# Transformer layer: two gated feed-forward blocks around attention and state-space mixing

A Trainium2 kernel in Tile, and a series of changes to it. Each change is traced through the code, then its result is given.

The kernel runs one layer on eight token tiles of 128 rows: a first gated feed-forward block, a mixing block with attention and a state-space part, and a second gated feed-forward block, with the residual kept in DRAM in `x_d`. Most float32 matmuls are done as three float32r products by `mm3`, after `split` has written a high part on `act` and a low part on `dve` or `pool`. Most SBUF tiles come from the pool `slots` and PSUM tiles from the pool `banks`, both with `bufs=1`, so two tiles of one tag cannot be live together. Rotations such as `o_rot`, `mb` and `tr_rot` choose the tags, and `Stream` and `Weights` load and convert weights ahead of use. The tile framework derives semaphore waits from the recorded accesses and passes a slot on only after every access of its tile.

## The inputs

The reference program's inputs, by name, type and shape:

~~~text
x: float32 [1, 1024, 1024]
c: float32 [1, 1024]
w_ada: float32 [1, 1024, 9216]
b_ada: float32 [1, 9216]
g_pre_ff1: float32 [1, 1024]
g_post_ff1: float32 [1, 1024]
w1_gate: float32 [1, 1024, 2816]
w1_up: float32 [1, 1024, 2816]
w1_down: float32 [1, 2816, 1024]
g_pre_mix: float32 [1, 1024]
g_post_mix: float32 [1, 1024]
w_in: float32 [1, 1024, 1280]
attn_sinks: float32 [1, 8]
ssm_a_re: float32 [1, 32, 64]
ssm_a_im: float32 [1, 32, 64]
ssm_log_step: float32 [1, 32]
ssm_b_re: float32 [1, 32, 64, 16]
ssm_b_im: float32 [1, 32, 64, 16]
ssm_c_re: float32 [1, 32, 16, 64]
ssm_c_im: float32 [1, 32, 16, 64]
ssm_d: float32 [1, 512]
ssm_w_glu: float32 [1, 512, 512]
ssm_b_glu: float32 [1, 512]
g_attn_out: float32 [1, 512]
g_ssm_out: float32 [1, 512]
w_out: float32 [1, 1024, 1024]
g_pre_ff2: float32 [1, 1024]
g_post_ff2: float32 [1, 1024]
w2_gate: float32 [1, 1024, 2816]
w2_up: float32 [1, 1024, 2816]
w2_down: float32 [1, 2816, 1024]
~~~

## The kernel

This version passes the check below. Parts that the changes do not touch are left out, as marked.

~~~python
from contextlib import ExitStack
import numpy as np
import concourse.bass as bass
import concourse.tile as tile
from concourse import mybir
from concourse.masks import make_identity
from concourse._compat import with_exitstack
F32 = mybir.dt.float32
F32R = mybir.dt.float32r
I32 = mybir.dt.int32
AF = mybir.ActivationFunctionType
ALU = mybir.AluOpType
MUL, ADD, SUB, MAX, MIN = ALU.mult, ALU.add, ALU.subtract, ALU.max, ALU.min
P = 128
D = 1024
NK = 8
NT = 8
FF = 2816
NF = FF // P
EPS = 1e-6
NH = 8
BIG = 12582912.0
NEG = -1.0e30
@with_exitstack
def tile_layer(ctx: ExitStack, tc: tile.TileContext, a: dict, out: bass.AP, stage: str = "all"):
    nc = tc.nc
    pe, act, dve, pool, sp = nc.tensor, nc.scalar, nc.vector, nc.gpsimd, nc.sync
    cp = ctx.enter_context(tc.tile_pool(name="consts", bufs=1))
    sb = ctx.enter_context(tc.tile_pool(name="slots", bufs=1))
    sm = ctx.enter_context(tc.tile_pool(name="small", bufs=4))
    ps = ctx.enter_context(tc.tile_pool(name="banks", bufs=1, space=bass.MemoryType.PSUM))
    dr = ctx.enter_context(tc.tile_pool(name="dram", bufs=1, space=bass.MemoryType.DRAM))
    uid = [0]
    def slot(tag, shape, dt=F32):
        uid[0] += 1
        return sb.tile([P] + list(shape), dt, tag=tag, name=f"{tag}_{uid[0]}")
    def bank(tag, shape=(512,)):
        uid[0] += 1
        return ps.tile([P] + list(shape), F32, tag=tag, name=f"{tag}_{uid[0]}")
    def small(n, name):
        uid[0] += 1
        return sm.tile([P, n], F32, tag=f"s_{name}_{n}", name=f"s{uid[0]}")
    class Rot:
        def __init__(self, *tags):
            self.tags, self.i = tags, 0
        def __call__(self):
            t = self.tags[self.i % len(self.tags)]
            self.i += 1
            return t
    def names(c, *idx):
        return tuple(f"{c}{i}" for i in idx)
    def split(hi, lo, src, eng=dve):
        act.copy(hi, src)
        eng.tensor_tensor(lo, src, hi.bitcast(F32), op=SUB)
    def mm3(psum, wh, wl, xh, xl, first, last):
        pe.matmul(psum, wh, xh, start=first, stop=False)
        pe.matmul(psum, wh, xl, start=False, stop=False)
        pe.matmul(psum, wl, xh, start=False, stop=last)
    tr_rot = Rot("b6", "b7")
    o_rot = Rot(*names("h", *range(8)))
    ident = cp.tile([P, P], F32, name="ident")
    make_identity(nc, ident)
    ones = cp.tile([P, 2], F32, name="ones")
    pool.memset(ones, 1.0)
    cols = cp.tile([P, 136], F32, name="cols")
    modc = cp.tile([P, 72], F32, name="modc")
    gsc = cp.tile([P, 3, 8], F32, name="gsc")
    ggc = cp.tile([P, 3, 8], F32, name="ggc")
    r8 = cp.tile([P, 16], F32, name="r8")
    rstd_a, rstd_s, ss_a = (cp.tile([P, 8], F32, name=x) for x in ("rstd_a", "rstd_s", "ss_a"))
    sink = cp.tile([P, NH], F32, name="sink")
    crow = slot("c0", [D])
    sp.dma_start(crow, a["c"].partition_broadcast(P))
    act.activation(crow, crow, AF.Silu)
# ... lines 75 to 78 left out
    x_d = [a["x"], dr.tile([NT, P, D], F32, name="x1_d"), dr.tile([NT, P, D], F32, name="x2_d"), out]
    row_d = dr.tile([3, D], F32, name="row_d")
    e_d = dr.tile([4, P, 4, 2, P], F32, name="e_d")
    f_d = dr.tile([4, P, 2, 4, P], F32, name="f_d")
    tw_d = dr.tile([4, P, 2, 512], F32, name="tw_d")
    kp_d = dr.tile([512, 240], F32, name="kp_d")
    g_ds = [dr.tile([NF // 2, 7, P, 512], F32, name=f"g_d{i}") for i in range(2)]
    def rsqrt(v, n):
        s, y = small(n, "rss"), small(n, "rsy")
        act.activation(s, v, AF.Sqrt)
        dve.reciprocal(y, s)
        dve.scalar_tensor_tensor(s, y, -0.5, y, op0=MUL, op1=MUL)
        dve.tensor_tensor(s, s, v, op=MUL)
        dve.scalar_tensor_tensor(y, s, 1.5, y, op0=ADD, op1=MUL)
        return y
    def rstd_of(ss, n, count):
        v = small(n, "rsv")
        dve.tensor_scalar(v, ss, 1.0 / count, EPS, op0=MUL, op1=ADD)
        return rsqrt(v, n)
    def row_rstd(src, junk):
        ss = small(1, "ss")
        act.activation(junk, src, AF.Square, accum_out=ss)
        return rstd_of(ss, 1, D)
    def ada_load(j, tag):
        w = slot(tag, [D])
        sp.dma_start(w, a["w_ada"][j])
        return w
    def ada_block(j, w):
        return dve.tensor_tensor_reduce(w, w, crow, 1.0, b_ada[:, j : j + 1], MUL, ADD, modc[:, j : j + 1])
    def ada_late(j, w):
        pool.tensor_tensor(w, w, crow, op=MUL)
        return lambda: act.activation(w, w, AF.Identity, accum_out=modc[:, j : j + 1])
    def mod(v):
        return modc[:, 8 * v : 8 * v + 8]
    def gate_row(n, v, half):
        g = ggc[:, n, :]
        if half:
            dve.scalar_tensor_tensor(g, mod(v), 0.5, gains[:, 2 * n + 1, :], op0=MUL, op1=MUL)
        else:
            dve.tensor_tensor(g, mod(v), gains[:, 2 * n + 1, :], op=MUL)
        pool.dma_start(row_d[n].rearrange("(k p) -> p k", p=P), g)
    def scale_cols(n, v, ks=slice(0, 8)):
        dve.scalar_tensor_tensor(gsc[:, n, ks], mod(v)[:, ks], 1.0, gains[:, 2 * n, ks], op0=ADD, op1=MUL)
    def load_row(n, tag):
        r = slot(tag, [D])
        sp.dma_start(r, row_d[n].partition_broadcast(P))
        return r
    def turned(xs, b, scale=None):
        pt = bank(tr_rot(), [4, P])
        for kk in range(4):
            k = 4 * b + kk
            xk = xs[:, k * P : (k + 1) * P]
            if scale is None:
                pe.transpose(pt[:, kk, :], xk, ident)
            else:
                pe.matmul(pt[:, kk, :], xk, scale, start=True, stop=True)
        return pt
    def to_hf(t, xs, hf, *ns, scale=None):
        for b, n in enumerate(ns):
            pt = turned(xs, b, scale)
            for kk in range(4):
                k = 4 * b + kk
                dst = hf[k][:, t * P : (t + 1) * P]
                if n is None and b == 0:
                    act.copy(dst, pt[:, kk, :])
                elif n is None:
                    dve.tensor_copy(dst, pt[:, kk, :])
                elif b == 0:
                    act.activation(
                        dst, pt[:, kk, :], AF.Identity, scale=gsc[:, n, k : k + 1], bias=mod(3 * n)[:, k : k + 1]
                    )
                else:
                    dve.tensor_scalar(
                        dst, pt[:, kk, :], gsc[:, n, k : k + 1], mod(3 * n)[:, k : k + 1], op0=MUL, op1=ADD
                    )
    def by_j(x, c, n):
        return x.rearrange("p (j c) -> p j c", j=8)[:, :, c : c + n]
    def to_mix(t, xs, stage, b, i):
        pt = turned(xs, b)
        for kk in range(4):
            k = 4 * b + kk
            dst, src = by_j(stage[k], 16 * i, 16), pt[:, kk, :].rearrange("p (j l) -> p j l", j=8)
            scale, shift = gsc[:, 1, k : k + 1], mod(3)[:, k : k + 1]
            if b == 0:
                act.activation(dst, src, AF.Identity, scale=scale, bias=shift)
            else:
                dve.tensor_scalar(dst, src, scale, shift, op0=MUL, op1=ADD)
    def split_mix(ts, stage, hm, ks):
        for k in ks:
            split(*(by_j(x[k], 16 * ts[0], 16 * len(ts)) for x in hm), by_j(stage[k], 0, 16 * len(ts)))
    def epilogue(n, t, f, grow, x_tag, j_tag, g_tag, normed, eng=dve):
        xt, junk, g = slot(x_tag, [D]), slot(j_tag, [D]), slot(g_tag, [D])
        sp.dma_start(xt, x_d[n][t])
        r = row_rstd(f, junk)
        eng.tensor_tensor(g, f, grow, op=MUL)
        dve.scalar_tensor_tensor(xt, g, r[:, 0:1], xt, op0=MUL, op1=ADD)
        sp.dma_start(x_d[n + 1][t], xt)
        if normed:
            r = row_rstd(xt, f)
            act.activation(f, xt, AF.Identity, scale=r[:, 0:1])
    def epilogue_half(n, t, f, grow, x_tag, j_tag, g_tag, normed):
        xt, junk, g = slot(x_tag, [D]), slot(j_tag, [D]), slot(g_tag, [D])
        sp.dma_start(xt, x_d[n][t])
        halves = slice(0, 512), slice(512, D)
        ss = small(2, "ssh")
        lo, hi = halves
        act.activation(junk[:, hi], f[:, hi], AF.Square, accum_out=ss[:, 1:2])
        pool.tensor_tensor(g[:, hi], f[:, hi], grow[:, hi], op=MUL)
        dve.tensor_scalar(ss[:, 1:2], ss[:, 1:2], 1.0 / D, EPS, op0=MUL, op1=ADD)
        def finish():
            act.activation(junk[:, lo], f[:, lo], AF.Square, accum_out=ss[:, 0:1])
            dve.tensor_tensor(g[:, lo], f[:, lo], grow[:, lo], op=MUL)
            v = small(1, "ssv")
            dve.scalar_tensor_tensor(v, ss[:, 0:1], 1.0 / D, ss[:, 1:2], op0=MUL, op1=ADD)
            r = rsqrt(v, 1)
            if normed:
                dve.scalar_tensor_tensor(xt, g, r[:, 0:1], xt, op0=MUL, op1=ADD)
                sp.dma_start(x_d[n + 1][t], xt)
                r = row_rstd(xt, f)
                act.activation(f, xt, AF.Identity, scale=r[:, 0:1])
            else:
                for h, eng in zip(halves, (sp, act)):
                    dve.scalar_tensor_tensor(xt[:, h], g[:, h], r[:, 0:1], xt[:, h], op0=MUL, op1=ADD)
                    eng.dma_start(x_d[n + 1][t][:, h], xt[:, h])
        return finish
    class Weights:
        ORDER = ("1", "6", "2", "5", "7", "3", "4")
        def __init__(self, w, first_tags, eng):
            self.w, self.first_tags, self.eng = w, first_tags, eng
            self.seq = [(u, m) for u in range(2, NF) for m in self.ORDER]
            self.raw, self.state, self.ops, self.n = {}, {}, {}, 0
            self.r_rot = Rot(*names("r", 0, 1, 2, 3))
            self.w_rot = Rot(*names("w", 0, 1, 2, 3))
            self.t_rot = Rot("t0", "t1")
        def load(self, u, c):
            if u >= NF or (u, c) in self.raw:
                return
            r = slot(self.r_rot(), [2, 512])
            sp.dma_start(r, self.w[u // 2, u % 2, c])
            self.raw[u, c] = r
            self.state.setdefault(u, {})
        def first(self, c):
            for u in range(2):
                self.load(u, c)
                for f in range(2):
                    op = slot(self.w_rot() if c == 0 else self.first_tags[2 * u + f], [2, 512], F32R)
                    split(op[:, 0], op[:, 1], self.raw[u, c][:, f], self.eng if c == 0 else dve)
                    self.ops[u, f, c] = op
        def conv(self, upto):
            while self.n < min(upto, len(self.seq)):
                u, m = self.seq[self.n]
                for i in range(2):
                    self.load(u, i)
                r0, r1, st = self.raw[u, 0], self.raw[u, 1], self.state[u]
                b11, b12, b21, b22 = r0[:, 0], r0[:, 1], r1[:, 0], r1[:, 1]
                if m == "6":
                    dve.tensor_tensor(b11, b12, b11, op=SUB)
                    st["t2"] = slot(self.t_rot(), [512])
                    dve.tensor_tensor(st["t2"], b22, b11, op=SUB)
                if m == "7":
                    dve.tensor_tensor(b12, b22, b12, op=SUB)
                if m == "4":
                    dve.tensor_tensor(st["t2"], b21, st["t2"], op=SUB)
                src = {"1": b11, "6": st.get("t2"), "2": b21, "5": b11, "7": b12, "3": b22, "4": st.get("t2")}[m]
                op = slot(self.w_rot(), [2, 512], F32R)
                split(op[:, 0], op[:, 1], src)
                self.ops[u, m] = op
                self.n += 1
                if m == "4":
                    for i in range(2):
                        self.load(u + 2, i)
    A_OF = {"1": "a11", "2": "a12", "3": "s4", "4": "a22", "5": "s1", "6": "s2", "7": "s3"}
    class GateUp:
        def __init__(self, n, wt, hf, slots, eng):
            self.g_d, self.wt, self.hf, self.slots, self.eng = g_ds[n // 2], wt, hf, slots, eng
            self.pb_rot = Rot(*names("b", 0, 1, 2, 3, 4, 5))
            self.A, self.pb, self.st = {}, {}, {}
        def q(self, r, c, k):
            return self.hf[4 * c + k][:, 512 * r : 512 * r + 512]
        def put(self, name, k, src):
            o = slot(self.slots[name][k], [2, 512], F32R)
            split(o[:, 0], o[:, 1], src, self.eng if name == "a12" and k % 2 else dve)
            self.A.setdefault(name, []).append(o)
        def block(self, r, c, k):
            self.put(f"a{r + 1}{c + 1}", k, self.q(r, c, k))
        def s12(self):
            q = self.q
            for k in range(4):
                dve.tensor_tensor(q(1, 1, k), q(1, 0, k), q(1, 1, k), op=ADD)
                self.put("s1", k, q(1, 1, k))
                pool.tensor_tensor(q(1, 0, k), q(0, 0, k), q(1, 0, k), op=SUB)
            for k in range(4):
                dve.tensor_tensor(q(1, 1, k), q(1, 1, k), q(0, 0, k), op=SUB)
                self.put("s2", k, q(1, 1, k))
                pool.tensor_tensor(q(0, 1, k), q(0, 1, k), q(1, 1, k), op=SUB)
        def s34(self):
            for k in range(4):
                self.put("s3", k, self.q(1, 0, k))
            for k in range(4):
                self.put("s4", k, self.q(0, 1, k))
        def first(self, r, c, between=None):
            for k in range(4):
                x = self.A[f"a{r + 1}{c + 1}"][k]
                for u in range(2):
                    for f in range(2):
                        if c == 0 and k == 0:
                            self.pb[r, u, f] = bank(f"b{4 * r + 2 * u + f}")
                        w = self.wt.ops[u, f, c][:, :, k * P : (k + 1) * P]
                        mm3(self.pb[r, u, f], w[:, 0], w[:, 1], x[:, 0], x[:, 1], c == 0 and k == 0, c == 1 and k == 3)
                if between:
                    between(k)
        def first_done(self, r):
            for f in range(2):
                s = slot(o_rot(), [512])
                act.activation(s, self.pb[r, 0, f], AF.Silu)
                dve.tensor_tensor(s, s, self.pb[r, 1, f], op=MUL)
                self.result(0, r, f, s)
            if r == 1:
                self.sums(0, [slot(o_rot(), [512]) for _ in range(4)])
        def result(self, pair, r, f, s):
            self.st[r, f] = s
            if (r, f) != (1, 0):
                sp.dma_start(self.g_d[pair, {(0, 0): 0, (0, 1): 1, (1, 1): 3}[r, f]], s)
        def sums(self, pair, dst):
            a11, a12, a21, a22 = (self.st[i] for i in ((0, 0), (0, 1), (1, 0), (1, 1)))
            s1, s2, s3, s4 = dst
            for m, d, x, y, op in ((7, s3, a11, a21, SUB), (5, s1, a21, a22, ADD), (6, s2, s1, a11, SUB), (3, s4, a12, s2, SUB)):
                self.eng.tensor_tensor(d, x, y, op=op)
                sp.dma_start(self.g_d[pair, m - 1], d)
        def rest(self, hook):
            U = {}
            wt = self.wt
            def step(u, m):
# ... lines 312 to 314 left out
                for k in range(4):
                    wk = op[:, :, k * P : (k + 1) * P]
                    mm3(pb, wk[:, 0], wk[:, 1], x[k][:, 0], x[k][:, 1], k == 0, k == 3)
                def done(r, f, src):
                    if u % 2 == 0:
                        act.activation(src, src, AF.Silu)
                        st[r, f] = src
                    else:
                        s = U[u - 1][r, f]
                        dve.tensor_tensor(s, s, src, op=MUL)
                        self.result(u // 2, r, f, s)
                def new(key):
                    st[key] = slot(o_rot(), [512])
                    return st[key]
                def add(dst, x):
                    dve.tensor_tensor(dst, x, pb, op=ADD)
                    return dst
# ... lines 332 to 353 left out
    NH_F = NF // 2
    PRODUCTS = ("1", "2", "5", "6", "3", "7")
    def down(n, wd, then, hook, last):
# ... lines 357 to 365 left out
        def upto(key, n_, most, f):
            while state[key] < min(n_, most):
                f(state[key])
                state[key] += 1
        def load(s):
            m, i = PRODUCTS[s // NH_F], s % NH_F
            g = slot(raw_rots[0 if s < 4 else 1 if m != "7" else 2](), [512])
            sp.dma_start(g, g_d[i, int(m) - 1])
            raw[s] = g
            if m in "12":
                if m == "1":
                    L[i] = slot(f"a{i}", [2, 512])
                tc.keep_in_program_order(sp.dma_start(L[i][:, int(m) - 1], wd[i, int(m) - 1, :, 0]))
            elif m in "56":
                if m == "5":
                    R[i] = slot(f"a{16 + i}", [2, 512])
                tc.keep_in_program_order(sp.dma_start(R[i][:, int(m) - 5], wd[i, int(m) - 5, :, 1]))
        def sums(s):
            m, i = PRODUCTS[s // NH_F], s % NH_F
            if m == "5":
                pool.tensor_tensor(L[i][:, 0], R[i][:, 0], L[i][:, 0], op=SUB)
            elif m == "6":
                pool.tensor_tensor(L[i][:, 0], R[i][:, 1], L[i][:, 0], op=SUB)
            elif m == "3":
                pool.tensor_tensor(L[i][:, 1], L[i][:, 1], L[i][:, 0], op=SUB)
            elif m == "7":
                pool.tensor_tensor(R[i][:, 0], R[i][:, 1], R[i][:, 0], op=SUB)
        def conv(s):
            m, i = PRODUCTS[s // NH_F], s % NH_F
            upto("load", s + 1, ns, load)
            upto("sum", s + 3, min(ns, state["load"]), sums)
            src = {"1": L[i][:, 0], "2": L[i][:, 1], "5": L[i][:, 0], "6": L[i][:, 0]}.get(m)
            if src is None:
                src = R[i][:, "73".index(m)]
            g = raw.pop(s)
            x, w = slot(a_rot(), [2, 512], F32R), slot(w_rot(), [2, 512], F32R)
            split(x[:, 0], x[:, 1], g)
            split(w[:, 0], w[:, 1], src)
            ops[s] = (x, w)
            upto("load", s + 7 if s > 3 else s + 5, ns, load)
        def last_load(s):
            t, c, nc_ = pieces[s]
            g = slot(piece_rot(), [nc_, P])
            sp.dma_start(g, g_d[c : c + nc_, 3, :, t * P : (t + 1) * P].rearrange("i p t -> p i t"))
            last_raw[s] = g
        def last_conv(s):
            upto("lload", s + 1, len(pieces), last_load)
            g = last_raw.pop(s)
            x = slot(last_rot(), [2, pieces[s][2], P], F32R)
            split(x[:, 0], x[:, 1], g)
            last_ops[s] = x
            upto("lload", s + 3, len(pieces), last_load)
# ... lines 418 to 486 left out
    AT = (1, 1, 0, 1, 0, 1, 0, 1, 0, 1, 0, 1)
    mb = Rot(*names("b", *range(8)))
    class Stream:
        def __init__(self, items, r_rot, ahead):
            self.items, self.r_rot, self.ahead = items, r_rot, ahead
            self.raw, self.ready, self.i = {}, {}, 0
        def load(self, upto):
            while self.i < min(upto, len(self.items)):
                ap, shape = self.items[self.i][:2]
                r = slot(self.r_rot(), shape)
                sp.dma_start(r, ap)
                self.raw[self.i] = r
                self.i += 1
        def conv(self, i):
            if i >= len(self.items) or i in self.ready:
                return
            self.load(i + 1)
            ap, shape, th, tl, *gain = self.items[i]
            hi, lo = slot(th, shape, F32R), slot(tl, shape, F32R)
            r = self.raw.pop(i)
            if gain:
                act.activation(hi, r, AF.Identity, scale=gain[0])
                dve.scalar_tensor_tensor(lo, r, gain[0], hi.bitcast(F32), op0=MUL, op1=SUB)
            else:
                split(hi, lo, r)
            self.ready[i] = (hi, lo)
            self.load(i + 1 + self.ahead)
        def get(self, i):
            self.conv(i)
            return self.ready.pop(i)
    QKV = (0, 2, 1, 3, 4, 5)
    def mix_streams():
        sets = [("w2", "w3"), ("w0", "w1"), ("q4", "q3"), ("q0", "q1"), ("q2", "q5"), ("q6", "q7")]
        ins = [(a["w_qkv"][i], [NK, P], *sets[j]) for j, i in enumerate(QKV)]
        us = [(a["w_u"][i], [2, 512], f"q{2 * i}", f"q{2 * i + 1}") for i in range(4)]
        outs = [("a24", "a25"), ("a26", "a27"), ("w0", "w1"), ("w2", "w3")]
        outs2 = outs[:2] + [("a0", "a1"), ("a2", "a3")]
        late = [(a["w_out"][i], [D], *outs[i], g_attn[:, i : i + 1]) for i in range(4)]
        late += [(a["w_glu"][i], [4, P], f"h{4 + 2 * (i % 2)}", f"h{5 + 2 * (i % 2)}") for i in range(4)]
        shares = [(a["w_out"][4 + i], [D], *outs2[i], g_ssm[:, i : i + 1]) for i in range(4)]
        return Stream(ins, Rot(*names("r", 2, 3, 0, 1)), 3), Stream(us, Rot("w2", "w3"), 1), Stream(late, Rot("a14", "a15", "a14", "a15", "r0", "c0", "r0", "c0"), 1), Stream(shares, Rot(*names("w", 0, 1, 2, 3)), 3)
    def mix(hm, st, st_u, late, shares, todo, start):
        def hk(k, lo):
            return hm[lo][k]
        kT, vT = slot("a16", [D]), slot("a17", [D])
        qT = [slot(f"a{18 + m}", [D]) for m in range(4)]
        v_hi, v_lo = slot("a22", [NT, P], F32R), slot("a23", [NT, P], F32R)
        dsts = [kT, vT] + qT
        wq = {}
        def project(i, hf):
            wh, wl = wq[i]
            pb = bank(mb(), [8, 64])
            for k in range(NK):
                xh, xl = (hk(k, lo).rearrange("p (j c) -> p j c", j=8)[:, :, 64 * hf : 64 * hf + 64] for lo in range(2))
                mm3(pb, wh[:, k, :], wl[:, k, :], xh, xl, k == 0, k == NK - 1)
            blocks = dsts[i][:, 512 * hf : 512 * hf + 512].rearrange("p (t j l) -> p t j l", t=4, j=8)
            act.mul(blocks, pb.rearrange("p j (t l) -> p t j l", t=4), 0.125 if i >= 2 else 1.0)
            if i == 1:
                pt = bank(mb(), [4, P])
                for k in range(4):
                    t = 4 * hf + k
                    pe.transpose(pt[:, k, :], vT[:, t * P : (t + 1) * P], ident)
                split(v_hi[:, 4 * hf : 4 * hf + 4, :], v_lo[:, 4 * hf : 4 * hf + 4, :], pt)
        for j, i in enumerate(QKV):
            wq[i] = st.get(j)
            st.conv(j + 1)
            project(i, 0)
            if todo and j < 2:
                for f in todo[: 4 if j == 0 else None]:
                    f()
                todo = todo[4:]
# ... lines 558 to 563 left out
        A = {}
# ... lines 565 to 600 left out
        def at_turn(t):
            nk = 1 if t == 0 else 2
            pr = A.pop(t)
            A[t] = {}
            for kv in range(2):
                for b in range(2 - nk, 2):
                    pt = bank(mb(), [4, P])
                    for m in range(4):
                        pe.transpose(pt[:, m, :], pr[4 * kv + m][:, b * P : (b + 1) * P], ident)
                    A[t][kv, b] = ph, pl = slot(o_rot(), [512], F32R), slot(o_rot(), [512], F32R)
                    split(ph, pl, pt.rearrange("p m q -> p (m q)"))
# ... lines 612 to 642 left out
        def at(n):
            if 3 <= n < NT + 3:
                at_values(n - 3)
            if 2 <= n < NT + 2:
                at_turn(n - 2)
            if n < NT:
                at_scores(n)
        wu, un = [], []
        def project_u(j):
            pb = bank(mb())
            for k in range(NK):
                hh, hl = (hk(k, lo)[:, j * P : (j + 1) * P] for lo in range(2))
                wh, wl = (w[:, k % 2, :] for w in wu[k // 2])
                pe.matmul(pb, hh, wh, start=k == 0, stop=False)
                pe.matmul(pb, hh, wl, start=False, stop=False)
                pe.matmul(pb, hl, wh, start=False, stop=k == NK - 1)
            for q in range(4):
                act.copy(un[q][:, :, j, :], pb[:, q * P : (q + 1) * P].rearrange("p (g h) -> p g h", g=8))
# ... lines 661 to 676 left out
        B = {}
# ... lines 678 to 692 left out
        W = [slot(t, [2, 512]) for t in names("a", 4, 5, 6)]
# ... lines 694 to 717 left out
            def v3(x):
                return x.rearrange("p (g c) -> p g c", g=4)[:, :, 0 : P - 1]
# ... lines 720 to 748 left out
        def y_split(q):
            y_hl[q] = tuple(slot(t, [D], F32R) for t in names("q", *((0, 2), (4, 6), (1, 3), (5, 7))[q]))
            split(*y_hl[q], y_t[q])
        acc = []
        def out_a(t):
            acc.append(slot(("r1", "r2", "r3", "a14", "a15", "a4", "a5", "a6")[t], [D]))
            tk = slice(t * P, (t + 1) * P)
            for dh in range(2):
                dk = slice(dh * 512, dh * 512 + 512)
                pb = bank(mb())
                for m in range(4):
                    mm3(pb, mix_a[0][m][:, tk], mix_a[1][m][:, tk], wo[m][0][:, dk], wo[m][1][:, dk], m == 0, m == 3)
                dve.tensor_scalar(acc[t][:, dk], pb, rstd_a[:, t : t + 1], None, op0=MUL)
        wo, mix_a = [], []
        def more(n):
            if n < NT + 3:
                at(n)
            if n == NT + 2:
                late.load(1)
                dve.tensor_copy(rstd_a, rstd_of(ss_a, 8, 512))
                mix_a.extend([slot(f"a{16 + 4 * i + m}", [D], F32R) for m in range(4)] for i in range(2))
                for m in range(4):
                    split(mix_a[0][m], mix_a[1][m], ag[m])
                wo.extend(late.get(i) for i in range(4))
            return n + 1
# ... lines 774 to 785 left out
        ss_load(3)
        while n < NT + 3:
            n = more(n)
        ss_state(3)
# ... lines 790 to 800 left out
        y_split(3)
        shares.load(4)
        late.conv(4)
        late.conv(5)
        if stage == "ypre":
            for q in range(4):
                sp.dma_start(out[q], y_t[q])
            return None
        mix_s = [[slot(f"a{16 + 2 * m + i}", [D], F32R) for i in range(2)] for m in range(4)]
        sqs = slot("a7", [D])
        y_rot, s_rot = Rot("t0", "t1", "h0", "h1"), Rot("h2", "h3")
        for m in range(4):
            gh, gl = late.get(4 + m)
            for hf in range(2):
                tk = slice(hf * 512, hf * 512 + 512)
                pb = bank(mb())
                for k in range(4):
                    mm3(pb, gh[:, k, :], gl[:, k, :], y_hl[k][0][:, tk], y_hl[k][1][:, tk], k == 0, k == 3)
                y2 = slot(y_rot(), [512])
                act.activation(y2, pb, AF.Sigmoid, bias=b_glu[:, m : m + 1])
                dve.tensor_tensor(y2, y2, y_t[m][:, tk], op=MUL)
                split(mix_s[m][0][:, tk], mix_s[m][1][:, tk], y2)
                if m == 0:
                    act.activation(sqs[:, tk], y2, AF.Square)
                else:
                    s2 = slot(s_rot(), [512])
                    act.activation(s2, y2, AF.Square)
                    pool.tensor_tensor(sqs[:, tk], sqs[:, tk], s2, op=ADD)
            if m < 2:
                late.conv(6 + m)
            shares.conv(m)
        wo = [shares.get(i) for i in range(4)]
        grow = load_row(1, "a12")
        hf = [slot(f"q{k}", [D]) for k in range(NK)]
        g2 = start(hf)
        wt = g2.wt
        x_rot = Rot("a10", "a11")
        def turn(t):
            to_hf(t, acc[t], hf, 2, 2)
        for t in range(NT):
            tk = slice(t * P, (t + 1) * P)
            pbs = [bank(f"b{(2 * t + dh) % 6}") for dh in range(2)]
            for dh, pb in enumerate(pbs):
                dk = slice(dh * 512, dh * 512 + 512)
                for m in range(4):
                    mm3(pb, mix_s[m][0][:, tk], mix_s[m][1][:, tk], wo[m][0][:, dk], wo[m][1][:, dk], m == 0, m == 3)
            if t == 0:
                pc = bank(tr_rot(), [8])
                for i in range(NT):
                    pe.matmul(pc[:, i : i + 1], sqs[:, i * P : (i + 1) * P], ones[:, 0:1], start=True, stop=True)
                dve.tensor_copy(rstd_s, rstd_of(pc, 8, 512))
            for dh, pb in enumerate(pbs):
                dk = slice(dh * 512, dh * 512 + 512)
                dve.scalar_tensor_tensor(acc[t][:, dk], pb, rstd_s[:, t : t + 1], acc[t][:, dk], op0=MUL, op1=ADD)
            epilogue(1, t, acc[t], grow, x_rot(), "a13", ("c0", "a8")[t % 2], True, pool)
            if t >= 3:
                turn(t - 3)
            if t == 3:
                for u in range(2):
                    wt.load(u, 0)
            if t == 5:
                for u in range(2):
                    wt.load(u, 1)
                wt.first(0)
            if t >= 6:
                for k in range(3) if t == 6 else (3,):
                    g2.block(0, 0, k)
        if stage == "mix":
            return None
        g2.first(0, 0, lambda k: turn({0: 5, 2: 6}[k]) if k % 2 == 0 else None)
        for k in range(4):
            g2.block(0, 1, k)
        wt.first(1)
        g2.first(0, 1, lambda k: turn(7) if k == 1 else None)
        for k in range(4):
            g2.block(1, 0, k)
        g2.first(1, 0)
# ... lines 878 to 880 left out
    def prep_steps():
        spr = ctx.enter_context(tc.tile_pool(name="ssm", bufs=1))
        V = {}
        def T(name, shape=(16,)):
            if name not in V:
                V[name] = spr.tile([P] + list(shape), F32, name=name)
            return V[name]
# ... lines 888 to 998 left out
        def cmul(dr_, di_, ar, ai, br, bi, tm, neg):
            pool.tensor_tensor(dr_, ar, br, op=MUL)
            pool.tensor_tensor(tm, ai, bi, op=MUL)
            pool.tensor_tensor(dr_, dr_, tm, op=SUB)
            pool.tensor_tensor(di_, ar, bi, op=MUL)
            pool.tensor_tensor(tm, ai, br, op=MUL)
            pool.tensor_tensor(di_, di_, tm, op=ADD)
            if neg:
                dve.tensor_scalar(di_, di_, -1.0, None, op0=MUL)
        def step_e(q):
            gs = slice(4 * q, 4 * q + 4)
            G = {}
            def compute():
                G["g"] = gr, gi = [slot(t, [4, 8, 16]) for t in ("q3", "q4")]
                tm = slot("q5", [4, 8, 16])
                sh = [P, 4, 8, 16]
                rv, bb = V["rv"], V["bb"]
                pr, pi = (rv[:, i, gs, :].unsqueeze(3).broadcast_to(sh) for i in range(2))
                br, bi = (bb[:, i, gs, :].unsqueeze(2).broadcast_to(sh) for i in range(2))
                cmul(gr, gi, pr, pi, br, bi, tm, False)
            def products():
                et = slot("c0", [4, 2, P])
                for ri, g in enumerate(G["g"]):
                    pt = bank(tr_rot(), [4, P])
                    for k in range(4):
                        pe.transpose(pt[:, k, :], g[:, k].rearrange("p j h -> p (j h)"), ident)
                    act.copy(et[:, :, ri, :], pt)
                pool.dma_start(e_d[q], et)
            return compute, products
        def step_f(q):
            gs = slice(4 * q, 4 * q + 4)
            G = {}
# ... lines 1031 to 1049 left out
            def products():
                bd = V["bd"]
                pk = bank(tr_rot(), [P])
                for g in range(4):
                    for ri, f in enumerate(G["f"]):
# ... lines 1055 to 1060 left out
                        )
                ks = slot("c0", [P])
                act.copy(ks, pk)
                dve.scalar_tensor_tensor(ks[:, 0:16], V["delta"], d_col[:, q : q + 1], ks[:, 0:16], op0=MUL, op1=ADD)
                pool.dma_start(kp_d[q * P : (q + 1) * P, 112:240], ks)
            return compute, products
        def step_tw(q):
            gs = slice(4 * q, 4 * q + 4)
            sh = [P, 4, P]
            ang, n, t = (slot(x, [4, P]) for x in ("q3", "q4", "q5"))
# ... lines 1071 to 1079 left out
            dve.scalar_tensor_tensor(n, ang, -1.0, ang, op0=MUL, op1=MIN)
            tw = slot("c0", [2, 4, P])
            act.activation(tw[:, 0], n, AF.Sin, bias=V["hpi"][:, 0:1], scale=6.283185)
            act.activation(tw[:, 1], ang, AF.Sin, scale=6.283185)
            pool.dma_start(tw_d[q], tw.rearrange("p r g c -> p r (g c)"))
        def two(f, q):
            f(q)
            f(q + 1)
        steps = [step_base, lambda: two(step_tw, 0), lambda: two(step_tw, 2)]
        parts = [f(q) for q in range(4) for f in (step_e, step_f)]
        steps.append(parts[0][0])
        for i in range(1, 8):
            steps.append(lambda i=i: (parts[i - 1][1](), parts[i][0]()))
        steps.append(parts[7][1])
        return steps
    hf = [slot(f"q{k}", [D]) for k in range(NK)]
    w1 = Weights(a["w1_gu"], names("a", 4, 5, 6, 7), dve)
    g1 = GateUp(0, w1, hf, {
        "a11": names("a", 16, 17, 18, 19), "a12": names("a", 20, 21, 22, 23), "s1": names("a", 24, 25, 26, 27),
        "s2": names("a", 0, 1, 2, 3), "s3": names("a", 4, 5, 6, 7), "a21": names("a", 8, 9, 10, 11),
        "s4": names("a", 8, 9, 10, 11), "a22": names("a", 12, 13, 14, 15)}, dve)
    ada_rot = Rot(*names("a", 8, 9, 10, 11, 12, 13, 14, 15, 20, 21, 22, 23, 12, 13, 14, 15))
    def load_in_order(tag, src, shape=(D,)):
        w = slot(tag, shape)
        tc.keep_in_program_order(sp.dma_start(w, src))
        return w
    def norm_diag(t, c):
        r = row_rstd(xs[t], slot(f"a{24 + t}", [D]))
        diag = slot(f"h{4 * c + t}", [P])
        dve.tensor_scalar(diag, ident, r[:, 0:1], None, op0=MUL)
        return diag
    def ada_in(k, ws):
        ada_block(8 + k, ws[0])
        ada_late(k, ws[1])()
        dve.tensor_tensor(modc[:, k : k + 1], modc[:, k : k + 1], b_ada[:, k : k + 1], op=ADD)
        scale_cols(0, 1, slice(k, k + 1))
    def modulate(r, k):
        x = g1.q(r, k // 4, k % 4)
        dve.tensor_scalar(x, x, gsc[:, 0, k : k + 1], mod(0)[:, k : k + 1], op0=MUL, op1=ADD)
    def loads(c):
        xs = [load_in_order(f"a{4 * c + t}", x_d[0][4 * c + t]) for t in range(4)]
        ada = []
        for k in range(4 * c, 4 * c + 4):
            if k % 4 == 3:
                for u in range(2):
                    w1.load(u, c)
            ada.append([load_in_order(ada_rot(), a["w_ada"][j]) for j in (8 + k, k)])
        return xs, ada
    xs, ada = loads(0)
    for t in range(4):
        with tc.high_priority():
            to_hf(t, xs[t], hf, None, None, scale=norm_diag(t, 0))
    for k in range(4):
        ada_in(k, ada[k])
        modulate(0, k)
        g1.block(0, 0, k)
    w1.first(0)
    g1.first(0, 0)
    xs, ada = loads(1)
    for t in range(4):
        to_hf(4 + t, xs[t], hf, 0, None, scale=norm_diag(t, 1))
    for k in range(4):
        g1.block(1, 0, k)
    g1.first(1, 0)
    for k in range(4, 8):
        ada_in(k, ada[k - 4])
        for r in range(2):
            modulate(r, k)
            g1.block(r, 1, k - 4)
    w1.first(1)
    g1.first(0, 1)
    sp.dma_start(sink, a["sinks"].partition_broadcast(P))
    def second_half(g):
        for i in range(2):
            g.wt.load(2, i)
        g.first_done(0)
        g.wt.conv(3)
        g.s12()
        g.first(1, 1)
        g.first_done(1)
        g.s34()
    second_half(g1)
    ada_rest = [j for v in (2, 4, 3, 5, 7, 6, 8) for j in range(8 * v, 8 * v + 8)]
    rest_rot = Rot(*names("q", *range(6)))
    prep, ada_open, ada_raw, by_pool = [], [], [], []
    def hook1(i):
        if i >= 4 and i % 3 and (ada_rest or ada_raw or ada_open):
            while ada_rest and len(ada_raw) < 4:
                j = ada_rest.pop(0)
                ada_raw.append((j, ada_load(j, rest_rot())))
            if i % 3 == 1:
                for f in ada_open:
# ... lines 1172 to 1191 left out
    def hook2(i):
        while prep and (i % 2 or i == NH_F - 1):
            prep.pop(0)()
            if i < NH_F - 1:
                break
    g1.rest(hook1)
    ins, us, late, shares = mix_streams()
    hm = [[], []]
    stages = {}
    def to_mix_(f, t):
        if t == 0:
            for lo in range(2):
                hm[lo].extend(slot(f"a{8 * lo + k}", [D], F32R) for k in range(NK))
        ts = [t for t in {0: (0, 1, 2, 3), 4: (4, 5), 5: (4, 5)}.get(t, (t,))]
        stage = stages.setdefault(ts[0], [])
        def steps(t, b):
            if not stage and len(ts) > 1:
                stage.extend(slot(f"h{k}", [P * len(ts)]) for k in range(NK))
            elif not stage:
                for i in range(2):
                    x = slot(f"t{i}" if t == 6 else f"h{i}", [4, P])
                    stage.extend(x[:, k] for k in range(4))
            to_mix(t, f[t], stage, b, t - ts[0])
        todo = [lambda t=t, b=b: steps(t, b) for t in (ts if t == 0 else [t]) for b in range(2)]
        if t != 4:
            todo += [lambda ks=ks: split_mix(ts, stage, hm, ks) for ks in (range(0, 4), range(4, 8))]
        return todo
    def before_mix():
        ins.load(3)
        ins.conv(0)
    def dump(n):
        for t in range(NT):
            xt = slot("q0", [D])
            sp.dma_start(xt, x_d[n][t])
            sp.dma_start(out[t], xt)
    todo = down(0, a["w1_d"], to_mix_, hook2, before_mix)
    if stage == "ffn1":
        return dump(1)
    def start(hf):
        return GateUp(2, Weights(a["w2_gu"], names("a", 16, 17, 18, 19), pool), hf, {
            "a11": names("a", 7, 9, 14, 15), "a12": names("a", 20, 21, 22, 23), "a21": names("a", 24, 25, 26, 27),
            "s4": names("a", 24, 25, 26, 27), "a22": names("a", 10, 11, 12, 13), "s1": names("a", 8, 4, 5, 6),
            "s2": names("a", 0, 1, 2, 3), "s3": names("a", 16, 17, 18, 19)}, pool)
    g2 = mix(hm, ins, us, late, shares, todo, start)
    if stage in ("u", "ypre"):
        return
    if stage == "mix":
        return dump(2)
    second_half(g2)
    g2.rest(lambda i: None)
    down(2, a["w2_d"], None, lambda i: None, lambda: None)
def _cols(v, n):
    return np.asarray(v, dtype=np.float32).reshape(n, P).T
def layout(i):
    g = {k: np.asarray(v) for k, v in i.items()}
    c = np.ascontiguousarray
    o = {}
    o["x"] = c(g["x"][0].reshape(NT, 16, 8, D).transpose(0, 2, 1, 3).reshape(NT, P, D))
    o["c"] = c(g["c"][0])
    o["w_ada"] = c(g["w_ada"][0].T.reshape(72, P, D))
# ... lines 1252 to 1269 left out
    def states(v):
        return v.reshape((16, P) + v.shape[2:]).swapaxes(0, 1)
# ... lines 1272 to 1276 left out
    o["k_delta"] = c(np.tile(np.eye(16, dtype=np.float32), (8, 1)))
# ... lines 1278 to 1284 left out
def unlayout(y):
    return np.ascontiguousarray(y.reshape(NT, 8, 16, D).transpose(0, 2, 1, 3)).reshape(1, NT * P, D)
_OUT = (NT, P, D)
def kernel(**inputs):
# ... lines 1289 to 1292 left out
    for name, v in layout(inputs).items():
        arrays[f"in_{name}"] = v
        aps[name] = nc.dram_tensor(f"in_{name}", v.shape, mybir.dt.from_np(v.dtype), kind="ExternalInput").ap()
    out = nc.dram_tensor("out_x", _OUT, F32, kind="ExternalOutput").ap()
# ... lines 1297 to 1301 left out
~~~

## The check

Each version is built for the chip and then run in the instruction-level simulator with its race detector on. The run must end, and the outputs must be finite and agree with the reference within bounds. A version can fail by a data race (a PSUM bank conflict among them), a semaphore race, a deadlock, NaN or inf, wrong values, a read of memory that it has not written, or a refusal by the build. The simulator fills memory that was never written with NaN and refuses most reads of bytes that still belong to an earlier tile. Tile gives a tile its slot at its first write; tiles of one tag take their slots in the order in which the code first writes them, while other ready work may be reordered; a deadlock over slots is found when the kernel is built.

## Change 1, to the kernel above

~~~diff
--- before.py
+++ after.py
@@ -123,19 +123,15 @@
         r = slot(tag, [D])
         sp.dma_start(r, row_d[n].partition_broadcast(P))
         return r
-    def turned(xs, b, scale=None):
+    def turned(xs, b):
         pt = bank(tr_rot(), [4, P])
         for kk in range(4):
             k = 4 * b + kk
-            xk = xs[:, k * P : (k + 1) * P]
-            if scale is None:
-                pe.transpose(pt[:, kk, :], xk, ident)
-            else:
-                pe.matmul(pt[:, kk, :], xk, scale, start=True, stop=True)
+            pe.transpose(pt[:, kk, :], xs[:, k * P : (k + 1) * P], ident)
         return pt
-    def to_hf(t, xs, hf, *ns, scale=None):
+    def to_hf(t, xs, hf, *ns):
         for b, n in enumerate(ns):
-            pt = turned(xs, b, scale)
+            pt = turned(xs, b)
             for kk in range(4):
                 k = 4 * b + kk
                 dst = hf[k][:, t * P : (t + 1) * P]
@@ -808,11 +804,14 @@
             return None
         mix_s = [[slot(f"a{16 + 2 * m + i}", [D], F32R) for i in range(2)] for m in range(4)]
         sqs = slot("a7", [D])
-        y_rot, s_rot = Rot("t0", "t1", "h0", "h1"), Rot("h2", "h3")
-        for m in range(4):
-            gh, gl = late.get(4 + m)
-            for hf in range(2):
-                tk = slice(hf * 512, hf * 512 + 512)
+        y_rot = Rot("t0", "t1")
+        glu, wo = [], []
+        def gate(hf):
+            tk = slice(hf * 512, hf * 512 + 512)
+            for m in range(4):
+                if hf == 0:
+                    glu.append(late.get(4 + m))
+                gh, gl = glu[m]
                 pb = bank(mb())
                 for k in range(4):
                     mm3(pb, gh[:, k, :], gl[:, k, :], y_hl[k][0][:, tk], y_hl[k][1][:, tk], k == 0, k == 3)
@@ -823,48 +822,54 @@
                 if m == 0:
                     act.activation(sqs[:, tk], y2, AF.Square)
                 else:
-                    s2 = slot(s_rot(), [512])
+                    s2 = slot("a8", [512])
                     act.activation(s2, y2, AF.Square)
                     pool.tensor_tensor(sqs[:, tk], sqs[:, tk], s2, op=ADD)
-            if m < 2:
-                late.conv(6 + m)
-            shares.conv(m)
-        wo = [shares.get(i) for i in range(4)]
-        grow = load_row(1, "a12")
+                if hf == 0:
+                    if m < 2:
+                        late.conv(6 + m)
+                    shares.conv(m)
+        def share(t):
+            tk = slice(t * P, (t + 1) * P)
+            pbs = [bank(f"b{(2 * t + dh) % 6}") for dh in range(2)]
+            for m in range(4):
+                for dh, pb in enumerate(pbs):
+                    dk = slice(dh * 512, dh * 512 + 512)
+                    mm3(pb, mix_s[m][0][:, tk], mix_s[m][1][:, tk], wo[m][0][:, dk], wo[m][1][:, dk], m == 0, m == 3)
+            if t % 4 == 0:
+                pc = bank(tr_rot(), [4])
+                for i in range(4):
+                    pe.matmul(pc[:, i : i + 1], sqs[:, (t + i) * P : (t + i + 1) * P], ones[:, 0:1], start=True, stop=True)
+                dve.tensor_copy(rstd_s[:, t : t + 4], rstd_of(pc, 4, 512))
+            for dh, pb in enumerate(pbs):
+                dk = slice(dh * 512, dh * 512 + 512)
+                dve.scalar_tensor_tensor(acc[t][:, dk], pb, rstd_s[:, t : t + 1], acc[t][:, dk], op0=MUL, op1=ADD)
+            tags = (f"w{t % 2}", "w2", ("c0", "w3")[t % 2]) if t < 4 else (f"a{10 + t % 2}", "a13", ("c0", "a8")[t % 2])
+            epilogue(1, t, acc[t], grow, *tags, True, pool)
+        def turn(t):
+            to_hf(t, acc[t], hf, 2, 2)
+        gate(0)
+        wo.extend(shares.get(i) for i in range(4))
+        grow = load_row(1, "a9")
+        for t in range(4):
+            share(t)
+        gate(1)
         hf = [slot(f"q{k}", [D]) for k in range(NK)]
         g2 = start(hf)
         wt = g2.wt
-        x_rot = Rot("a10", "a11")
-        def turn(t):
-            to_hf(t, acc[t], hf, 2, 2)
-        for t in range(NT):
-            tk = slice(t * P, (t + 1) * P)
-            pbs = [bank(f"b{(2 * t + dh) % 6}") for dh in range(2)]
-            for dh, pb in enumerate(pbs):
-                dk = slice(dh * 512, dh * 512 + 512)
-                for m in range(4):
-                    mm3(pb, mix_s[m][0][:, tk], mix_s[m][1][:, tk], wo[m][0][:, dk], wo[m][1][:, dk], m == 0, m == 3)
-            if t == 0:
-                pc = bank(tr_rot(), [8])
-                for i in range(NT):
-                    pe.matmul(pc[:, i : i + 1], sqs[:, i * P : (i + 1) * P], ones[:, 0:1], start=True, stop=True)
-                dve.tensor_copy(rstd_s, rstd_of(pc, 8, 512))
-            for dh, pb in enumerate(pbs):
-                dk = slice(dh * 512, dh * 512 + 512)
-                dve.scalar_tensor_tensor(acc[t][:, dk], pb, rstd_s[:, t : t + 1], acc[t][:, dk], op0=MUL, op1=ADD)
-            epilogue(1, t, acc[t], grow, x_rot(), "a13", ("c0", "a8")[t % 2], True, pool)
-            if t >= 3:
-                turn(t - 3)
-            if t == 3:
+        for t in range(4, NT):
+            share(t)
+            if t < 6:
+                turn(2 * t - 8)
+                turn(2 * t - 7)
                 for u in range(2):
-                    wt.load(u, 0)
+                    wt.load(u, t - 4)
             if t == 5:
-                for u in range(2):
-                    wt.load(u, 1)
                 wt.first(0)
             if t >= 6:
                 for k in range(3) if t == 6 else (3,):
                     g2.block(0, 0, k)
+        turn(4)
         if stage == "mix":
             return None
         g2.first(0, 0, lambda k: turn({0: 5, 2: 6}[k]) if k % 2 == 0 else None)
@@ -1103,11 +1108,10 @@
         w = slot(tag, shape)
         tc.keep_in_program_order(sp.dma_start(w, src))
         return w
-    def norm_diag(t, c):
-        r = row_rstd(xs[t], slot(f"a{24 + t}", [D]))
-        diag = slot(f"h{4 * c + t}", [P])
-        dve.tensor_scalar(diag, ident, r[:, 0:1], None, op0=MUL)
-        return diag
+    def x_in(xi, junk):
+        r = row_rstd(xi, slot(junk, [D]))
+        act.activation(xi, xi, AF.Identity, scale=r[:, 0:1])
+        return xi
     def ada_in(k, ws):
         ada_block(8 + k, ws[0])
         ada_late(k, ws[1])()
@@ -1128,7 +1132,7 @@
     xs, ada = loads(0)
     for t in range(4):
         with tc.high_priority():
-            to_hf(t, xs[t], hf, None, None, scale=norm_diag(t, 0))
+            to_hf(t, x_in(xs[t], f"a{24 + t}"), hf, None, None)
     for k in range(4):
         ada_in(k, ada[k])
         modulate(0, k)
@@ -1137,7 +1141,7 @@
     g1.first(0, 0)
     xs, ada = loads(1)
     for t in range(4):
-        to_hf(4 + t, xs[t], hf, 0, None, scale=norm_diag(t, 1))
+        to_hf(4 + t, x_in(xs[t], f"a{24 + t}"), hf, 0, None)
     for k in range(4):
         g1.block(1, 0, k)
     g1.first(1, 0)
~~~

The change scales `xs` rows in place instead of through a diagonal matmul, and runs the gated projection and output shares in two token halves, with new tags. Two things are to be checked: whether each `glu` pair in `h4` to `h7` holds its own weights until `gate(1)` has read it, and whether `w0` to `w3` and `c0` are free when the first four `epilogue` calls write them.

`late` puts `w_glu` items 0 and 2 in `h4` and `h5`, items 1 and 3 in `h6` and `h7`, and `slots` has `bufs=1`. `gate(1)` reads all four pairs again through `glu[m]`. So `glu[0]` and `glu[1]` keep their slots until its groups m = 0 and m = 1 have run, and `late.conv(6)` and `late.conv(7)` must wait for that.

Those two groups take two successive tags of `mb`. Earlier in code, `share(0)` to `share(3)` use every tag from `b0` to `b5` and read `mix_s[3]`, while `pc` uses one of `b6` and `b7` and reads `sqs[:, 0:512]`, summed through m = 3. All of these need `gate(0)` complete, so at most one tag is free and at least one group waits. If m = 0 waits, `glu[2]` never gets `h4`; if m = 1 waits, `glu[3]` never gets `h6`. Then `gate(0)` cannot complete, and the circle closes.

`shares.conv(m)` empties `w0` to `w3`. `c0` holds raw item 7 until `late.conv(7)`, which waits until `glu[1]` leaves `h6`.

Verdict: it deadlocks.

Result: the version deadlocked.

~~~text
DeadlockException: Deadlock detected!
Tile a10_1651_9319 (needed by I-9322, InstDMACopy from kernel.py::167) is waiting for a slot of tag 'a10' of pool 'slots' (bufs=1); all of that tag's slots are held by a10_1353_7861.
Tile a11_1670_9417 (needed by I-9420, InstDMACopy from kernel.py::167) is waiting for a slot of tag 'a11' of pool 'slots' (bufs=1); all of that tag's slots are held by a11_1354_7862.
Tile h6_1555_8879 (needed by I-8881, InstTensorCopy from kernel.py::53) is waiting for a slot of tag 'h6' of pool 'slots' (bufs=1); all of that tag's slots are held by h6_1533_8814.
Tile r1_1667_9387 (needed by I-9388, InstDMACopy from kernel.py::213) is waiting for a slot of tag 'r1' of pool 'slots' (bufs=1); all of that tag's slots are held by r1_1484_8470.
[cut]
~~~

## Change 2, to the kernel above

~~~diff
--- before.py
+++ after.py
@@ -522,7 +522,7 @@
         outs = [("a24", "a25"), ("a26", "a27"), ("w0", "w1"), ("w2", "w3")]
         outs2 = outs[:2] + [("a0", "a1"), ("a2", "a3")]
         late = [(a["w_out"][i], [D], *outs[i], g_attn[:, i : i + 1]) for i in range(4)]
-        late += [(a["w_glu"][i], [4, P], f"h{4 + 2 * (i % 2)}", f"h{5 + 2 * (i % 2)}") for i in range(4)]
+        late += [(a["w_glu"][i], [4, P], f"h{2 * i}", f"h{2 * i + 1}") for i in range(4)]
         shares = [(a["w_out"][4 + i], [D], *outs2[i], g_ssm[:, i : i + 1]) for i in range(4)]
         return Stream(ins, Rot(*names("r", 2, 3, 0, 1)), 3), Stream(us, Rot("w2", "w3"), 1), Stream(late, Rot("a14", "a15", "a14", "a15", "r0", "c0", "r0", "c0"), 1), Stream(shares, Rot(*names("w", 0, 1, 2, 3)), 3)
     def mix(hm, st, st_u, late, shares, todo, start):
~~~

The change gives each of the four `w_glu` pairs in `late` its own two tags from `h0` to `h7`, in place of two alternating pairs. Two things are to be checked: whether the `y2` and `s2` tiles in `h0` to `h3` can take their slots without a circular wait on `w_glu` reads, and whether earlier `o_rot` tiles in `h0` to `h3` are finished when `late.conv` writes there.

The four `w_glu` pairs now sit in `h0`/`h1`, `h2`/`h3`, `h4`/`h5` and `h6`/`h7`. `y_rot` reaches `h0` and `h1` at m = 1, after the matmuls of m = 0, the last readers of that pair. `s_rot` reaches `h2` at m = 1, `hf` 0, while the pair in `h2`/`h3` is still to be read at m = 1, `hf` 1. Those matmuls read only `gh`, `gl` and `y_hl`, and their bank is the loop's fourth `mb` tag of eight, whose earlier tile belongs to code before the loop. They need no `s2`, so they may run ahead and free `h2` and `h3`. No wait leads back to `s2`.

The `o_rot` tiles of the first feed-forward block precede `mix`. Inside it, `at_turn(7)` takes its `ph` and `pl` at n = 9, and `at(10)` calls `at_values(7)`, the last attention call. The loop `while n < NT + 3` ends before `late.conv(4)`. A slot passes on only when all accesses of its tile are done, so each write of `hi` or `lo` waits for work that stands earlier in code.

Verdict: it passes the check.

Result: the version passed the check.

## Change 3, to the kernel above

~~~diff
--- before.py
+++ after.py
@@ -222,7 +222,7 @@
                 self.load(u, c)
                 for f in range(2):
                     op = slot(self.w_rot() if c == 0 else self.first_tags[2 * u + f], [2, 512], F32R)
-                    split(op[:, 0], op[:, 1], self.raw[u, c][:, f], self.eng if c == 0 else dve)
+                    split(op[:, 0], op[:, 1], self.raw[u, c][:, f])
                     self.ops[u, f, c] = op
         def conv(self, upto):
             while self.n < min(upto, len(self.seq)):
@@ -257,7 +257,7 @@
             return self.hf[4 * c + k][:, 512 * r : 512 * r + 512]
         def put(self, name, k, src):
             o = slot(self.slots[name][k], [2, 512], F32R)
-            split(o[:, 0], o[:, 1], src, self.eng if name == "a12" and k % 2 else dve)
+            split(o[:, 0], o[:, 1], src)
             self.A.setdefault(name, []).append(o)
         def block(self, r, c, k):
             self.put(f"a{r + 1}{c + 1}", k, self.q(r, c, k))
~~~

The change drops the engine argument from the `split` calls in `Weights.first` and `GateUp.put`, so their subtractions always run on `dve`. Two things are to be checked: whether the second feed-forward block's `dve` work can be ordered without a circular wait over `w0` to `w3` and `a20` to `a23`, and whether each low part is still complete before `mm3` reads it.

`split` keeps its default `eng=dve`, and the first feed-forward block passed `dve` already. In the second block six subtractions leave `pool`: four in `first(0)` and two in `put` for `a12` at k = 1 and 3. In each, `act.copy` makes the first write. The tiles before them in `w0` to `w3` are raw `shares` tiles, read by `shares.conv(0)` to `shares.conv(3)` ahead of the loop over t. In `a20` to `a23` they are `mix_s[2]` and `mix_s[3]`, last read by the matmuls of t = 7, ahead of `g2.block(0, 1, k)`. Those matmuls need `b2` and `b3`, which the `dve` addition of t = 4 empties. Every wait points to earlier code, so no circle forms.

`mm3` reads both halves of these tiles later in code, and the recorded write of the low half gives the matmul a wait on whichever engine made it. The Trainium skill's VectorE page gives FP32 internal compute, and its GPSIMD page says the ordinary elementwise path computes in fp32, so the low part stays an fp32 subtraction.

Verdict: it passes the check.

Result: the version passed the check.
